# Attention phase: score lead ramped from 72 to 104 tiles, larger p0 ring, deeper inverse-sum ring, SBUF layout repacked

A Trainium2 kernel in raw Bass, reviewed for correctness before it was run.

## The reference

~~~python
import math
import jax
import jax.numpy as jnp
from jax import lax
import numpy as np
D_MODEL = 1024
BATCH = 1
SEQ = 2048
DEPTH = 1
N_MIXERS = 2
N_DIFF_LAYERS = (DEPTH + N_MIXERS - 1) // N_MIXERS
N_RET_LAYERS = DEPTH // N_MIXERS
DIFF_HEADS = 8
DIFF_HEAD_DIM = D_MODEL // DIFF_HEADS // 2
DIFF_V_DIM = 2 * DIFF_HEAD_DIM
Q_BLOCK = 128
NUM_BUCKETS = 32
MAX_EXACT = NUM_BUCKETS // 2
MAX_DISTANCE = 128
RET_HEADS = 4
RET_QK_DIM = D_MODEL
RET_HEAD_DK = RET_QK_DIM // RET_HEADS
RET_V_DIM = 2 * D_MODEL
RET_HEAD_DV = RET_V_DIM // RET_HEADS
RET_CHUNK = 128
RET_IN_DIM = 2 * RET_QK_DIM + 2 * RET_V_DIM
N_GROUPS = 4
EXPERTS_PER_GROUP = 8
N_EXPERTS = N_GROUPS * EXPERTS_PER_GROUP
TOP_K_INNER = 2
EXPERT_FF = D_MODEL // 2
ROW_BLOCK = 128
RMS_EPS = 1e-6
SUBLN_EPS = 1e-5
kernel_name = "hybrid_diffattn_retnet_hmoe"
def rms_norm(x, g, eps=RMS_EPS):
    xf = x.astype(jnp.float32)
    y = xf * lax.rsqrt(jnp.mean(xf * xf, axis=-1, keepdims=True) + eps)
    return (y * g.astype(jnp.float32)).astype(x.dtype)
def t5_bucket(rel):
    n = jnp.maximum(rel, 0)
    is_small = n < MAX_EXACT
    nf = jnp.maximum(n, MAX_EXACT).astype(jnp.float32)
    large = MAX_EXACT + (jnp.log(nf / MAX_EXACT) / math.log(MAX_DISTANCE / MAX_EXACT)
                         * (NUM_BUCKETS - MAX_EXACT)).astype(jnp.int32)
    large = jnp.minimum(large, NUM_BUCKETS - 1)
    return jnp.where(is_small, n, large)
def diff_lambda_init(layer_idx):
    return 0.8 - 0.6 * math.exp(-0.3 * layer_idx)
def differential_attention(h, w_in, lam_qk, subln_g, w_out, rel_table, lambda_init):
    B, S, D = h.shape
    proj = h @ w_in
    q, k, v = jnp.split(proj, [D, 2 * D], axis=-1)
    q = q.reshape(B, S, DIFF_HEADS, 2, DIFF_HEAD_DIM).transpose(3, 0, 2, 1, 4)
    k = k.reshape(B, S, DIFF_HEADS, 2, DIFF_HEAD_DIM).transpose(3, 0, 2, 1, 4)
    v = v.reshape(B, S, DIFF_HEADS, DIFF_V_DIM).transpose(0, 2, 1, 3)
    lq = lam_qk.astype(jnp.float32)
    lam = (jnp.exp(jnp.sum(lq[0] * lq[1])) - jnp.exp(jnp.sum(lq[2] * lq[3]))
           + lambda_init)
    scale = DIFF_HEAD_DIM ** -0.5
    nb = S // Q_BLOCK
    qb = q.reshape(2, B, DIFF_HEADS, nb, Q_BLOCK, DIFF_HEAD_DIM).transpose(3, 0, 1, 2, 4, 5)
    kpos = jnp.arange(S)
    def block(args):
        qblk, bi = args
        qpos = bi * Q_BLOCK + jnp.arange(Q_BLOCK)
        rel = qpos[:, None] - kpos[None, :]
        bias = rel_table[t5_bucket(rel)].transpose(2, 0, 1).astype(jnp.float32)
        s = jnp.einsum('ibhqd,ibhkd->ibhqk', qblk, k).astype(jnp.float32) * scale + bias
        s = jnp.where(rel >= 0, s, -jnp.inf)
        p = jax.nn.softmax(s, axis=-1)
        a = p[0] - lam * p[1]
        return jnp.einsum('bhqk,bhkd->bhqd', a.astype(v.dtype), v)
    o = lax.map(block, (qb, jnp.arange(nb)))
    o = o.transpose(1, 0, 3, 2, 4).reshape(B, S, DIFF_HEADS, DIFF_V_DIM)
    o = rms_norm(o, subln_g, SUBLN_EPS) * (1.0 - lambda_init)
    return o.reshape(B, S, D) @ w_out
def rotate_every_two(x):
    x1 = x[..., ::2]
    x2 = x[..., 1::2]
    return jnp.stack((-x2, x1), axis=-1).reshape(x.shape)
def retention_chunkwise(q, k, v):
    B, H, S, DK = q.shape
    DV = v.shape[-1]
    C = RET_CHUNK
    N = S // C
    log_gamma = jnp.log(1.0 - 2.0 ** (-5.0 - jnp.arange(H, dtype=jnp.float32)))
    pos = jnp.arange(C, dtype=jnp.float32)
    dist = pos[:, None] - pos[None, :]
    inner_decay = jnp.where(dist[None] >= 0,
                            jnp.exp(jnp.maximum(dist, 0.0)[None] * log_gamma[:, None, None]),
                            0.0)
    q_decay = jnp.exp((pos + 1.0)[None] * log_gamma[:, None])
    k_decay = jnp.exp((C - 1.0 - pos)[None] * log_gamma[:, None])
    chunk_decay = jnp.exp(C * log_gamma)
    qc = q.reshape(B, H, N, C, DK)
    kc = k.reshape(B, H, N, C, DK)
    vc = v.reshape(B, H, N, C, DV)
    scores = jnp.einsum('bhncd,bhnmd->bhncm', qc, kc) * inner_decay[None, :, None]
    inner = jnp.einsum('bhncm,bhnmv->bhncv', scores, vc)
    def step(state, xs):
        qn, kn, vn = xs
        cross = jnp.einsum('bhcd,bhdv->bhcv', qn * q_decay[None, :, :, None], state)
        state = (state * chunk_decay[None, :, None, None]
                 + jnp.einsum('bhcd,bhcv->bhdv', kn * k_decay[None, :, :, None], vn))
        return state, cross
    xs = (qc.transpose(2, 0, 1, 3, 4), kc.transpose(2, 0, 1, 3, 4), vc.transpose(2, 0, 1, 3, 4))
    _, cross = lax.scan(step, jnp.zeros((B, H, DK, DV), jnp.float32), xs)
    cross = cross.transpose(1, 2, 0, 3, 4)
    return (inner + cross).reshape(B, H, S, DV)
def retention(h, w_in, w_out):
    B, S, D = h.shape
    proj = h @ w_in
    q, k, v, g = jnp.split(proj, [RET_QK_DIM, 2 * RET_QK_DIM, 2 * RET_QK_DIM + RET_V_DIM], axis=-1)
    q = q.reshape(B, S, RET_HEADS, RET_HEAD_DK).transpose(0, 2, 1, 3).astype(jnp.float32)
    k = k.reshape(B, S, RET_HEADS, RET_HEAD_DK).transpose(0, 2, 1, 3).astype(jnp.float32)
    k = k * (RET_HEAD_DK ** -0.5)
    v = v.reshape(B, S, RET_HEADS, RET_HEAD_DV).transpose(0, 2, 1, 3).astype(jnp.float32)
    angle = 1.0 / (10000.0 ** jnp.linspace(0.0, 1.0, RET_HEAD_DK // 2, dtype=jnp.float32))
    angle = jnp.repeat(angle, 2)
    phase = jnp.arange(S, dtype=jnp.float32)[:, None] * angle[None, :]
    sin, cos = jnp.sin(phase), jnp.cos(phase)
    q = q * cos + rotate_every_two(q) * sin
    k = k * cos + rotate_every_two(k) * sin
    o = retention_chunkwise(q, k, v)
    o = o * lax.rsqrt(jnp.mean(o * o, axis=-1, keepdims=True) + RMS_EPS)
    o = o.transpose(0, 2, 1, 3).reshape(B, S, RET_V_DIM).astype(h.dtype)
    o = jax.nn.silu(g) * o
    return o @ w_out
def hierarchical_moe(h, w_group, b_group, w_expert, b_expert, w_gate, w_up, w_down):
    B, S, D = h.shape
    T = B * S
    ht = h.reshape(T, D)
    tok = jnp.arange(T)
    g_probs = jax.nn.softmax((ht @ w_group + b_group).astype(jnp.float32), axis=-1)
    g_idx = jnp.argmax(g_probs, axis=-1)
    g_p = jnp.max(g_probs, axis=-1)
    e_logits = (ht @ w_expert + b_expert).astype(jnp.float32).reshape(T, N_GROUPS, EXPERTS_PER_GROUP)
    e_sel = e_logits[tok, g_idx]
    top_v, top_i = lax.top_k(e_sel, TOP_K_INNER)
    top_w = jax.nn.softmax(top_v, axis=-1) * g_p[:, None]
    expert_id = (g_idx[:, None] * EXPERTS_PER_GROUP + top_i).reshape(-1)
    weight = top_w.reshape(-1)
    token = jnp.repeat(tok, TOP_K_INNER)
    order = jnp.argsort(expert_id)
    s_e, s_tok, s_w = expert_id[order], token[order], weight[order]
    counts = jnp.zeros((N_EXPERTS,), jnp.int32).at[expert_id].add(1)
    padded = ((counts + ROW_BLOCK - 1) // ROW_BLOCK) * ROW_BLOCK
    pad_end = jnp.cumsum(padded)
    pad_start = pad_end - padded
    start = jnp.cumsum(counts) - counts
    n_assign = T * TOP_K_INNER
    dest = pad_start[s_e] + (jnp.arange(n_assign) - start[s_e])
    n_blocks = (n_assign + ROW_BLOCK - 1) // ROW_BLOCK + N_EXPERTS
    n_rows = n_blocks * ROW_BLOCK
    row_tok = jnp.zeros((n_rows,), jnp.int32).at[dest].set(s_tok.astype(jnp.int32))
    row_w = jnp.zeros((n_rows,), jnp.float32).at[dest].set(s_w)
    block_e = jnp.clip(jnp.searchsorted(pad_end, jnp.arange(n_blocks) * ROW_BLOCK, side='right'),
                       0, N_EXPERTS - 1)
    xr = ht[row_tok].reshape(n_blocks, ROW_BLOCK, D)
    def expert_block(args):
        xb, e = args
        return (jax.nn.silu(xb @ w_gate[e]) * (xb @ w_up[e])) @ w_down[e]
    yr = lax.map(expert_block, (xr, block_e)).reshape(n_rows, D)
    y = jnp.zeros((T, D), h.dtype).at[row_tok].add(yr * row_w[:, None].astype(h.dtype))
    return y.reshape(B, S, D)
def setup_inputs(seed: int = 0) -> dict:
    key = jax.random.key(seed)
    ks = jax.random.split(key, 20)
    def nrm(k, shape, scale):
        return jax.random.normal(k, shape, jnp.float32) * scale
    return {
        "x": nrm(ks[0], (BATCH, SEQ, D_MODEL), 1.0),
        "rel_bias_table": nrm(ks[1], (NUM_BUCKETS, DIFF_HEADS), 0.2),
        "norm_mix": 1.0 + nrm(ks[2], (DEPTH, D_MODEL), 0.01),
        "norm_ffn": 1.0 + nrm(ks[3], (DEPTH, D_MODEL), 0.01),
        "norm_final": 1.0 + nrm(ks[4], (D_MODEL,), 0.01),
        "diff_w_in": nrm(ks[5], (N_DIFF_LAYERS, D_MODEL, 3 * D_MODEL), D_MODEL ** -0.5),
        "diff_lambda_qk": nrm(ks[6], (N_DIFF_LAYERS, 4, DIFF_HEAD_DIM), 0.1),
        "diff_subln": 1.0 + nrm(ks[7], (N_DIFF_LAYERS, DIFF_V_DIM), 0.01),
        "diff_w_out": nrm(ks[8], (N_DIFF_LAYERS, D_MODEL, D_MODEL), D_MODEL ** -0.5),
        "ret_w_in": nrm(ks[9], (N_RET_LAYERS, D_MODEL, RET_IN_DIM), D_MODEL ** -0.5),
        "ret_w_out": nrm(ks[10], (N_RET_LAYERS, RET_V_DIM, D_MODEL), RET_V_DIM ** -0.5),
        "moe_w_group": nrm(ks[11], (DEPTH, D_MODEL, N_GROUPS), D_MODEL ** -0.5),
        "moe_b_group": nrm(ks[12], (DEPTH, N_GROUPS), 0.01),
        "moe_w_expert": nrm(ks[13], (DEPTH, D_MODEL, N_EXPERTS), D_MODEL ** -0.5),
        "moe_b_expert": nrm(ks[14], (DEPTH, N_EXPERTS), 0.01),
        "moe_w_gate": nrm(ks[15], (DEPTH, N_EXPERTS, D_MODEL, EXPERT_FF), D_MODEL ** -0.5),
        "moe_w_up": nrm(ks[16], (DEPTH, N_EXPERTS, D_MODEL, EXPERT_FF), D_MODEL ** -0.5),
        "moe_w_down": nrm(ks[17], (DEPTH, N_EXPERTS, EXPERT_FF, D_MODEL), EXPERT_FF ** -0.5),
    }
def reference(x, rel_bias_table, norm_mix, norm_ffn, norm_final, diff_w_in, diff_lambda_qk,
              diff_subln, diff_w_out, ret_w_in, ret_w_out, moe_w_group, moe_b_group,
              moe_w_expert, moe_b_expert, moe_w_gate, moe_w_up, moe_w_down):
    for i in range(DEPTH):
        hn = rms_norm(x, norm_mix[i])
        j = i // N_MIXERS
        if i % N_MIXERS == 0:
            mix = differential_attention(hn, diff_w_in[j], diff_lambda_qk[j], diff_subln[j],
                                         diff_w_out[j], rel_bias_table, diff_lambda_init(i))
        else:
            mix = retention(hn, ret_w_in[j], ret_w_out[j])
        x = x + mix
        x = x + hierarchical_moe(rms_norm(x, norm_ffn[i]), moe_w_group[i], moe_b_group[i],
                                 moe_w_expert[i], moe_b_expert[i], moe_w_gate[i],
                                 moe_w_up[i], moe_w_down[i])
    return rms_norm(x, norm_final)
_drawn_inputs = setup_inputs
def setup_inputs(seed=0):
    import zlib
    import numpy as np
    out = dict(_drawn_inputs(seed))
    spreads = {}
    factors = {'norm_mix': 3.012,
     'norm_ffn': 3.744,
     'norm_final': 5.755,
     'diff_subln': 3.761,
     'moe_b_group': 7.57,
     'moe_b_expert': 4.816}
    for name, (base, spread) in spreads.items():
        noise = np.random.default_rng([zlib.crc32(name.encode()), seed]).standard_normal(out[name].shape)
        drawn = base * np.exp(spread * noise) if base else spread * noise
        out[name] = jnp.asarray(drawn.astype(out[name].dtype))
    for name, factor in factors.items():
        out[name] = (out[name] * factor).astype(out[name].dtype)
    return out
~~~

## The kernel before

This version passed the check below.

Parts that the change does not touch are left out, as marked.

~~~python
from contextlib import ExitStack
import concourse.bass as bass
from concourse import mybir
F32 = mybir.dt.float32
F32R = mybir.dt.float32r
I32 = mybir.dt.int32
U32 = mybir.dt.uint32
ALU = mybir.AluOpType
ACT = mybir.ActivationFunctionType
AX = mybir.AxisListType
P = 128
SEQ = 2048
D = 1024
TILES = SEQ // P
KC = D // P
HEADS = 8
HALF = 64
NEG = -1e30
LOWEST = -3e38
LAMBDA_INIT = 0.8 - 0.6
POOL_NOT = 20
def gate(eng, sem, value, passed):
    eng.wait_ge(sem, value)
    eng.sem_inc(passed, 1)
FIRST_QUAD = 2
# ... lines 26 to 31 left out
def project(nc, io, keep, scratch, sem):
    GROUPS = SEQ // 512
    WB = 256
    QKB = 2 * D // WB
    VB = D // WB
    BLOCKS = QKB + VB
    x_rows = io["x"].rearrange("o (t p) d -> (o t) p d", p=P)
    w_rows = io["diff_w_in"].rearrange("o (c p) n -> p (o c) n", p=P)
    with ExitStack() as ctx:
        def sb(name, shape, dt=F32):
            return ctx.enter_context(nc.sbuf_tensor(name, shape, dt))
# ... lines 43 to 57 left out
        ps = ctx.enter_context(nc.psum_tensor("ps1", [P, 8, 512], F32))
# ... lines 59 to 61 left out
        g_in, eps_set, w_in, w_split = s("g_in"), s("eps_set"), s("w_in"), s("w_split")
        squared, rooted, inverted, normed = s("squared"), s("rooted"), s("inverted"), s("normed")
        turned, hn_hi, hn_lo = s("turned"), s("hn_hi"), s("hn_lo")
        filled, out_hi, out_lo, w_hi_set = s("filled"), s("out_hi"), s("out_lo"), s("w_hi_set")
# ... lines 66 to 71 left out
        BANKS = 8
        MEASURED = 6
        TURNED0, HN_LO0, NORMED0, INVERTED0, SQUARED0 = 4, 2, 1, 1, 1
        QK_FILLS = QKB * BANKS
        V_FILLS = VB * TILES
# ... lines 77 to 142 left out
        def _(act):
            act.sem_inc(squared, 1)
            act.wait_ge(eps_set, 1)
            def measure(t):
# ... lines 147 to 151 left out
                if i == 3:
                    act.wait_ge(squared, t + 1 + SQUARED0)
                    if g >= 2:
                        act.wait_ge(inverted, g - 1 + INVERTED0)
                    nc.scalar.activation(root[:, g % 2, :], sumsq[:, g % 2, :], ACT.Sqrt, bias=eps[:, 0:1],
                                         scale=1.0 / D).then_inc(rooted, 1)
# ... lines 158 to 178 left out
        def _(dve):
            dve.sem_inc(out_lo, BANKS)
            dve.sem_inc(hn_lo, 2)
            for one in [w_split, inverted, normed, *stored]:
                dve.sem_inc(one, 1)
            dve.wait_ge(flipped, 1)
            nc.vector.tensor_copy(z0[:, :], ps[0:HEADS, 5, 0:1]).then_inc(z_set, 1)
            dve.wait_ge(z_set, 1)
            nc.vector.tensor_scalar(z[:, 0:2 * P], ps[0:HEADS, 5, 0:2 * P], z0[:, 0:1], HALF ** 0.5,
                                    ALU.subtract, ALU.mult).then_inc(z_set, 1)
            dve.wait_ge(z_set, 2)
            nc.vector.memset(z[:, 2 * P:3 * P], NEG).then_inc(z_set, 1)
            dve.wait_ge(g_in, 16)
            def scale(t):
                g, i = t // 4, t % 4
                if i == 0:
                    dve.wait_ge(rooted, g + 1)
                    if g >= 2:
                        dve.wait_ge(normed, (g - 1) * 4 + NORMED0)
                    nc.vector.reciprocal(rstd[:, g % 2, :], root[:, g % 2, :]).then_inc(inverted, 1)
                    dve.wait_ge(inverted, g + 1 + INVERTED0)
                nc.vector.scalar_tensor_tensor(out=x_tile(g, i), in0=x_tile(g, i), scalar=rstd[:, g % 2, i:i + 1],
                                               in1=g_row[:, :], op0=ALU.mult, op1=ALU.mult).then_inc(normed, 1)
            def split(b, slot, freed=None):
                dve.wait_ge(w_in, b * 16 + 16)
# ... lines 204 to 233 left out
        def _(pe):
# ... lines 235 to 249 left out
            TERMS = ((w_lo, hnT_hi), (w_hi, hnT_lo), (w_hi, hnT_hi))
# ... lines 251 to 256 left out
            mm.then_inc(flipped, 1)
            pe.wait_ge(hn_lo, TILES + 2)
            with pe.Fori(0, QKB // 2) as b2:
                for half in range(2):
                    pe.wait_ge(w_split, b2 * 2 + (half + 2))
                    for n in range(8):
                        if half == 0 and n == 2:
                            pe.wait_ge(z_set, 7)
                        pe.wait_ge(out_lo, b2 * 16 + (half * 8 + n + 1))
                        k = 0
                        for w, h in TERMS:
                            for c in range(KC):
                                mm = pe.matmul(ps[:, n, :], w[:, half, c, (n // 4) * P:(n // 4 + 1) * P],
                                               h[:, c, (n % 4) * 512:(n % 4 + 1) * 512], start=k == 0, stop=k == 23)
                                k += 1
                        mm.then_inc(filled, 1)
            with pe.Fori(0, VB // 2) as b2:
                for half in range(2):
                    pe.wait_ge(w_split, b2 * 2 + (QKB + half + 2))
                    for n in range(TILES):
                        pe.wait_ge(out_lo, b2 * (2 * TILES) + (QK_FILLS + half * TILES + n + 1))
                        k = 0
                        for w, h in TERMS:
                            for c in range(KC):
                                mm = pe.matmul(ps[:, n % 8, 0:WB], h[:, c, n * P:(n + 1) * P], w[:, half, c, :],
                                               start=k == 0, stop=k == 23)
                                k += 1
                        mm.then_inc(filled, 1)
def attend(nc, io, keep, scratch, sem):
    SCALE = HALF ** -0.5
    NEAR = 2 * P
    WIDE = 1024
    QUADS = (FIRST_QUAD, 0, 3, 1)
    LEAD = 72
    P0, P1 = 70 * 256, 24 * 256
    A_RING, V_LAG = 4, 2
    quads = [(h, j) for h in range(HEADS) for j in QUADS]
    rows = [(g, 4 * j + a) for g, (h, j) in enumerate(quads) for a in range(4)]
    pieces = []
    for r, (g, i) in enumerate(rows):
        w = (i + 1) * P
        for m in range(2):
            head = WIDE // 2 if w <= 3 * WIDE // 2 else WIDE
            for k0, n in [(0, w)] if w <= WIDE else [(0, head), (head, w - head)]:
                pieces.append((r, m, k0, n))
    units = [(g, k) for g, (h, j) in enumerate(quads) for k in range(4 * j + 4)]
    NG, NR, NC, NU = len(quads), len(rows), len(pieces), len(units)
    first_piece = [min(c for c in range(NC) if pieces[c][0] == r) for r in range(NR)]
    last_piece = [max(c for c in range(NC) if pieces[c][0] == r) for r in range(NR)]
    first_unit = [min(u for u in range(NU) if units[u][0] == g) for g in range(NG)]
    last_unit = [max(u for u in range(NU) if units[u][0] == g) for g in range(NG)]
    def tiles(u):
        g, k = units[u]
        return 4 - max(0, k - 4 * quads[g][1])
    BEGIN, END = -LEAD // 4, NU + 8
    slots, c, scored_cost, turned_cost = {}, 0, 0.0, 4 * BEGIN
    for n in range(BEGIN, END):
        start = c
        while c < NC and scored_cost < turned_cost + LEAD:
            scored_cost += pieces[c][3] / (2 * P)
            c += 1
        slots[n] = range(start, c)
        turned_cost += tiles(n) if 0 <= n < NU else 4
    slot_of = {c: n for n, cs in slots.items() for c in cs}
    def ring(capacity):
        at, live, offsets, frees, freed = 0, [], [], [], -1
        for r, (g, i) in enumerate(rows):
            w = (i + 1) * P
            if at + w > capacity:
                at = 0
            while any(o < at + w and at < o + n for _, o, n in live):
                freed = live.pop(0)[0]
            live.append((r, at, w))
            offsets.append(at)
            frees.append(freed)
            at += w
        return offsets, frees
    p0_at, p0_frees = ring(P0)
    p1_at, p1_frees = ring(P1)
    exps, soon, e_slot = {}, [], {}
    for n in range(BEGIN, END):
        soon += [(r, m) for r in range(NR) if slot_of[last_piece[r]] == n - 1 for m in range(2)]
        spent = 0
        exps[n] = []
        while soon and (spent < 640 or n >= NU):
            r, m = soon.pop(0)
            exps[n].append((r, m))
            spent += (rows[r][1] + 1) * P // 2 + 128
            e_slot[r] = n
    coefs = {n: [r for r in range(NR) if e_slot[r] == n - 1] for n in range(BEGIN, END)}
    turns, turn_of = [], {}
    for n in range(BEGIN, END):
        if 0 <= n < NU:
            turn_of["T", n] = len(turns)
            turns.append(("T", n))
        for g in range(NG):
            if last_unit[g] + V_LAG + 2 == n:
                turn_of["U", g] = len(turns)
                turns.append(("U", g))
    with ExitStack() as ctx:
        def sb(name, shape, dt=F32):
            return ctx.enter_context(nc.sbuf_tensor(name, shape, dt))
        k_st = (keep["k0"], sb("k_st", [P, 2, SEQ], F32R))
        v_st = sb("v_st", [P, 2, TILES, P])
        p0_ring = sb("p0_ring", [P, P0])
        p1_ring = keep["p1_ring"]
        aT = sb("aT", [P, A_RING, 512])
        oT = sb("oT", [P, 512])
        o_sb = sb("o_sb", [P, 2, 4, P])
        sb("gap", [P, 3072])
        sb("q_first_place", [P, 2, 2, 512], F32R)
        q_st = (keep["q_first"], sb("q_second", [P, 2, 2, 512], F32R))
        sb("near_place", [P, 2, NEAR])
        near = keep["near_both"]
        top = sb("top", [P, 4, 2, 3])
        shift = sb("shift", [P, 8, 2])
        sums = sb("sums", [P, 8, 2])
        inv = sb("inv", [P, 16, 2])
        coef = sb("coef", [P, 8, 1])
        lq = sb("lq", [P, 4, HALF])
        dots = sb("dots", [P, 2])
        nil = sb("nil", [P, D // 4])
        edots = sb("edots", [P, 2])
        neg_lam = sb("neg_lam", [P, 1])
        ps_s = ctx.enter_context(nc.psum_tensor("ps_s", [P, 2, WIDE], F32))
        ps_t = ctx.enter_context(nc.psum_tensor("ps_t", [P, 2, 512], F32))
        ps_o = ctx.enter_context(nc.psum_tensor("ps_o", [P, 2, 512], F32))
        ident = keep["ident"]
        s = lambda name: sem("b_" + name)
        k_in, v_in, q_in = ([s(f"{n}{k}") for k in range(2)] for n in ("k_in", "v_in", "q_in"))
        scored, taken, peaked, raised = s("scored"), s("taken"), s("peaked"), s("raised")
        inverted, coefed, scaled, mixed = s("inverted"), s("coefed"), s("scaled"), s("mixed")
        turned, t_out, summed = s("turned"), s("t_out"), s("summed")
        oT_set, o_set = s("oT_set"), s("o_set")
        o_out = [s("o_out0"), s("o_out1")]
        lq_in, dotted, lam_set = s("lq_in"), s("dotted"), s("lam_set")
        nil_set, nil_out, wo_in = s("nil_set"), s("nil_out"), s("wo_in")
        passed = sem("passed")
        block = ctx.enter_context(nc.Block())
        def p0(r, k0, k1):
            return p0_ring[:, p0_at[r] + k0:p0_at[r] + k1]
        def p1(r, k0, k1):
            return p1_ring[:, p1_at[r] + k0:p1_at[r] + k1]
        def load_k(eng, h):
            for hl in range(2):
                eng.dma_start(k_st[h % 2][hl * HALF:(hl + 1) * HALF].bitcast(F32),
                              scratch["qk"][HEADS + h, hl].rearrange("(m d) t -> d m t", m=2)).then_inc(k_in[h % 2], 16)
        def load_near(eng, h):
            eng.dma_start(near[:, h % 2, :], scratch["near"][h]).then_inc(k_in[h % 2], 16)
        def load_v(eng, h):
            eng.dma_start(v_st[:, h % 2], scratch["v"][h].rearrange("t p e -> p t e")).then_inc(v_in[h % 2], 16)
# ... lines 408 to 411 left out
        def _(sp):
# ... lines 413 to 420 left out
            for dump in (scratch["h2"], scratch["x2"]):
                sp.dma_start(dump[SEQ:SEQ + P].rearrange("p (k d) -> p k d", k=4),
                             nil[:, :].unsqueeze(1).to_broadcast([P, 4, D // 4])).then_inc(nil_out, 16)
            for n in range(BEGIN, END):
                for g in range(2, NG):
                    if slot_of[last_piece[4 * (g - 2) + 3]] + 1 == n:
# ... lines 427 to 436 left out
                for g in range(NG):
                    if last_unit[g] + V_LAG + 4 == n:
                        h, j = quads[g]
                        gate(sp, o_set, g + 1, passed)
                        sp.dma_start(scratch["o"][j * 512:(j + 1) * 512, h * P:(h + 1) * P].rearrange("(a p) e -> p a e", a=4),
                                     o_sb[:, g % 2]).then_inc(o_out[g % 2], 16)
                if n == NU:
                    gate(sp, mixed, NR, passed)
                    sp.dma_start(keep["wo_raw"], io["diff_w_out"].rearrange("o (c p) n -> p (o c) n", p=P)
# ... lines 446 to 450 left out
        def _(pool):
            pool.memset(nil[:, :], 0.0).then_inc(nil_set, 1)
            for r, (g, i) in enumerate(rows):
                w = (i + 1) * P
                pool.wait_ge(coefed, r + 1)
                pool.tensor_scalar(p1(r, 0, w), p1(r, 0, w), coef[:, r % 8, :], 0.0, ALU.mult, ALU.add).then_inc(scaled, 1)
                pool.wait_ge(scaled, r + 1)
                pool.tensor_tensor(p0(r, 0, w), p0(r, 0, w), p1(r, 0, w), ALU.add).then_inc(mixed, 1)
        @block.scalar
        def _(act):
            act.wait_ge(dotted, 2)
            nc.scalar.activation(edots[:, :], dots[:, :], ACT.Exp).then_inc(lam_set, 1)
            for n in range(BEGIN, END):
                if 0 <= n < NU:
                    a0 = 4 - tiles(n)
                    act.wait_ge(turned, turn_of["T", n] + 1)
# ... lines 467 to 476 left out
                for r, m in exps[n]:
                    act.wait_ge(peaked, r + 1)
                    p = (p0, p1)[m](r, 0, (rows[r][1] + 1) * P)
                    nc.scalar.activation(p, p, ACT.Exp, bias=shift[:, r % 8, m:m + 1],
                                         accum_out=sums[:, r % 8, m:m + 1]).then_inc(raised, 1)
        @block.vector
        def _(dve):
            dve.wait_ge(lq_in, 16)
            for k in range(2):
                nc.vector.tensor_tensor_reduce(lq[:, 2 * k, :], lq[:, 2 * k, :], lq[:, 2 * k + 1, :], 1.0, 0.0,
                                               ALU.mult, ALU.add, dots[:, k:k + 1]).then_inc(dotted, 1)
            def set_lambda():
                dve.wait_ge(lam_set, 1)
# ... lines 490 to 492 left out
            def take(c):
# ... lines 494 to 496 left out
                last = k0 + n == (i + 1) * P
                n_near = min(n, NEAR) if last else 0
                far = n - n_near
                if c == first_piece[r]:
                    if r % 16 == 0:
                        dve.wait_ge(k_in[h % 2], 48 * (h // 2 + 1))
                    if p0_frees[r] >= 0:
                        dve.wait_ge(turned, turn_of["T", last_unit[rows[p0_frees[r]][0]]] + 1)
                    if p1_frees[r] >= 0:
                        dve.wait_ge(mixed, p1_frees[r] + 1)
                p = (p0, p1)[m]
                dve.wait_ge(scored, c + 1)
                if far:
                    col = 0 if not last else 1
                    ins = nc.vector.tensor_scalar(p(r, k0, k0 + far), ps_s[:, c % 2, 0:far], SCALE, None,
                                                  ALU.mult, ALU.max, accum_out=top[:, r % 4, m, col:col + 1])
                if n_near:
                    ins = nc.vector.tensor_tensor_reduce(
                        p(r, k0 + far, k0 + n), ps_s[:, c % 2, far:n], near[:, h % 2, NEAR - n_near:NEAR],
                        SCALE, LOWEST, ALU.add, ALU.max, top[:, r % 4, m, 2:3])
                ins.then_inc(taken, 1)
            def peaks(r):
                i = rows[r][1]
                first = 0 if i >= 8 else 1 if i >= 2 else 2
                if r >= 8:
                    dve.wait_ge(raised, 2 * (r - 8) + 2)
                dve.wait_ge(taken, last_piece[r] + 1)
                nc.vector.tensor_reduce(shift[:, r % 8, :], top[:, r % 4, :, first:3], AX.X, ALU.max,
                                        negate=True).then_inc(peaked, 1)
            def weigh(r):
                if r == 0:
                    set_lambda()
                dve.wait_ge(raised, 2 * r + 2)
                nc.vector.reciprocal(inv[:, r % 16, :], sums[:, r % 8, :]).then_inc(inverted, 1)
                if r >= 8:
                    dve.wait_ge(scaled, r - 7)
                dve.wait_ge(inverted, r + 1)
                nc.vector.scalar_tensor_tensor(out=coef[:, r % 8, :], in0=sums[:, r % 8, 0:1], scalar=neg_lam[:, 0:1],
                                               in1=inv[:, r % 16, 1:2], op0=ALU.mult, op1=ALU.mult).then_inc(coefed, 1)
            def out(g):
                t = turn_of["U", g]
                dve.wait_ge(turned, t + 1)
                if g >= 2:
                    dve.wait_ge(o_out[g % 2], 16 * (g // 2))
                r = 4 * g % 16
                nc.vector.tensor_tensor(o_sb[:, g % 2], ps_t[:, t % 2, :].rearrange("p (a e) -> p a e", a=4),
                                        inv[:, r:r + 4, 0:1].to_broadcast([P, 4, P]), ALU.mult).then_inc(o_set, 1)
            for n in range(BEGIN, END):
                for c in slots[n]:
                    take(c)
                    if c == last_piece[pieces[c][0]]:
                        peaks(pieces[c][0])
                for g in range(NG):
                    if last_unit[g] + V_LAG + 2 == n:
                        out(g)
                for r in coefs[n]:
                    weigh(r)
        @block.tensor
        def _(pe):
            def score(c):
                r, m, k0, n = pieces[c]
                g, i = rows[r]
                h = quads[g][0]
                if c == first_piece[r]:
                    if r % 16 == 0:
                        pe.wait_ge(k_in[h % 2], 48 * (h // 2 + 1))
                    if r % 4 == 0:
                        pe.wait_ge(q_in[g % 2], 64 * (g // 2 + 1))
                if c >= 2:
                    pe.wait_ge(taken, c - 1)
                a = i % 4
                for j in range(0, n, 512):
                    e = min(512, n - j)
                    for hl in (1, 0):
                        mm = pe.matmul(ps_s[:, c % 2, j:j + e], q_st[g % 2][:, hl, m, a * P:(a + 1) * P],
                                       k_st[h % 2][:, m, k0 + j:k0 + j + e], start=hl == 1, stop=hl == 0)
                mm.then_inc(scored, 1)
            def ps_t_free(t):
# ... lines 575 to 602 left out
            def turn_back(g):
# ... lines 604 to 608 left out
                mm.then_inc(turned, 1)
            for n in range(BEGIN, END):
                for c in slots[n]:
                    score(c)
                if 0 <= n < NU:
                    turn(n)
                if 0 <= n - V_LAG < NU:
                    add_v(n - V_LAG)
                for g in range(NG):
                    if last_unit[g] + V_LAG + 2 == n:
                        turn_back(g)
EXPERTS = 32
GROUPS_E = 4
PER_GROUP = EXPERTS // GROUPS_E
FF = 512
FC = FF // P
ROUTES = GROUPS_E + EXPERTS
SLOTS = EXPERTS * SEQ + P
BLOCKS_MAX = 2 * SEQ // P + EXPERTS
COLS = 8
GS, DS = 4, 2
GC, DC = KC // GS, FC // DS
# ... lines 631 to 636 left out
def mix_and_route(nc, io, keep, scratch, sem):
    with ExitStack() as ctx:
        def sb(name, shape, dt=F32):
            return ctx.enter_context(nc.sbuf_tensor(name, shape, dt))
# ... lines 641 to 687 left out
        ps_a = ctx.enter_context(nc.psum_tensor("ps_a", [P, D], F32))
        ps_b = ctx.enter_context(nc.psum_tensor("ps_b", [P, D], F32))
        ps_c = ctx.enter_context(nc.psum_tensor("ps_c", [P, D], F32))
        ps_d = ctx.enter_context(nc.psum_tensor("ps_d", [P, 512], F32))
        ps_e = ctx.enter_context(nc.psum_tensor("ps_e", [P, 512], F32))
# ... lines 693 to 698 left out
        const_in, made, gain_in, gain_set, index_set = (
            s("const_in"), s("made"), s("gain_in"), s("gain_set"), s("index_set"))
        squared, summed, rooted, inverted, normed = (s(n) for n in ("squared", "summed", "rooted", "inverted", "normed"))
        turned, oT_hi_set, oT_lo_set, projected, x2_set = (s(n) for n in ("turned", "oT_hi", "oT_lo", "projected", "x2"))
        squared2, rooted2, inverted2, h2_set = (s(n) for n in ("squared2", "rooted2", "inverted2", "h2"))
# ... lines 704 to 714 left out
        DEEP = 5
        def steps(eng, step, after_first=None, before_loop=None):
            for n in range(DEEP):
                step(n, n % 2, n)
                if n == 0 and after_first:
                    after_first()
            if before_loop:
# ... lines 722 to 833 left out
        def _(dve):
# ... lines 835 to 843 left out
            dve.wait_ge(gain_in, 16)
            nc.vector.tensor_scalar(sub_gs[:, :], sub_g[:, :], 1.0 - LAMBDA_INIT, None, ALU.mult).then_inc(gain_set, 1)
            dve.wait_ge(made, 10)
            nc.vector.tensor_scalar(empty[:, :, 0], lanes[:, :], P - 1, SEQ, ALU.bitwise_and, ALU.bitwise_or
# ... lines 848 to 863 left out
            def step(n, par, at):
                if has(at, 2):
# ... lines 866 to 869 left out
                    dve.wait_ge(rooted2, t + (1 + ROOTED2_0))
                    nc.vector.reciprocal(ri2[:, :], rt2[:, :]).then_inc(inverted2, 1)
                    dve.wait_ge(inverted2, t + 1)
                    dve.wait_ge(h2_out[par], uses(t, par) + OUT0)
                    nc.vector.scalar_tensor_tensor(out=h2[:, par, :], in0=x2[:, par, :], scalar=ri2[:, 0:1],
                                                   in1=g2_row[:, :], op0=ALU.mult, op1=ALU.mult).then_inc(h2_set, 1)
                if has(at, 0):
                    dve.wait_ge(squared, n + 1)
                    nc.vector.tensor_reduce(ssh[:, :], sq[:, :].rearrange("p (h e) -> p h e", h=HEADS), AX.X,
                                            ALU.add).then_inc(summed, 1)
                    dve.wait_ge(rooted, n + 1)
                    nc.vector.reciprocal(rih[:, :], rth[:, :]).then_inc(inverted, 1)
                    dve.wait_ge(inverted, n + 1)
                    ot = o_t[:, par, :].rearrange("p (h e) -> p h e", h=HEADS)
                    nc.vector.tensor_tensor(ot, ot, rih[:, :].unsqueeze(2).to_broadcast([P, HEADS, P]),
                                            ALU.mult).then_inc(normed, 1)
                if has(at, 4):
                    choose(n - 4, par)
                if has(at, 5):
                    place(n - 5, 1 - par)
                if has(at, 0):
                    dve.wait_ge(oT_hi_set, n + 1)
                    nc.vector.scalar_tensor_tensor(out=oT_lo[:, par, :], in0=ps_a[:, :], scalar=sub_gs[:, 0:1],
                                                   in1=oT_hi[:, par, :].bitcast(F32), op0=ALU.mult,
                                                   op1=ALU.subtract).then_inc(oT_lo_set, 1)
            def choose(t, q):
# ... lines 896 to 898 left out
                link(nc.vector.tensor_tensor(le[:, :], ps_d[:, GROUPS_E:ROUTES], b_r[:, GROUPS_E:], ALU.add), True)
                link(nc.vector.max(gm[:, :], lg[:, :]), True)
                link(nc.vector.max_index(gi[:, :], gm[:, :], lg[:, :]))
                link(nc.vector.tensor_copy(gf[:, :], gi[:, 0:1]))
                nc.vector.tensor_scalar(g8[:, :], gf[:, :], float(PER_GROUP), None, ALU.mult)
                nc.vector.tensor_scalar(x5[:, q, 0:GROUPS_E], lg[:, 0:GROUPS_E], gm[:, 0:1], None, ALU.subtract)
                link(nc.vector.tensor_scalar(gmask[:, :], iota_ef[:, 0:GROUPS_E], gf[:, 0:1], None, ALU.is_equal))
                by_group = lambda a: a.rearrange("p (g j) -> p g j", g=GROUPS_E)
                link(nc.vector.tensor_tensor(by_group(em[:, :]), by_group(le[:, :]),
                                             gmask[:, :].unsqueeze(2).to_broadcast([P, GROUPS_E, PER_GROUP]), ALU.mult))
                link(nc.vector.tensor_reduce(es[:, :], em[:, :].rearrange("p (g j) -> p j g", g=GROUPS_E), AX.X, ALU.add), True)
                link(nc.vector.max(ev[:, :], es[:, :]), True)
                nc.vector.tensor_tensor(x5[:, q, 4:5], ev[:, 1:2], ev[:, 0:1], ALU.subtract)
                link(nc.vector.max_index(ei[:, :], ev[:, :], es[:, :]))
# ... lines 913 to 917 left out
            def place(t, q):
                link = chain(placed, t * 9)
                dve.wait_ge(ranked, t + 1)
                for j in range(2):
                    gate(dve, ranked, t + 1, passed)
                    link(nc.vector.tensor_tensor_reduce(junk[:, j, :], own[:, q, j, :], ps_e[:, 0:EXPERTS], 1.0, 0.0,
                                                        ALU.mult, ALU.add, rank[:, q, j:j + 1]))
                link(nc.vector.scalar_tensor_tensor(out=slot_f[:, :], in0=eid[:, q, :], scalar=float(SEQ),
                                                    in1=rank[:, q, :], op0=ALU.mult, op1=ALU.add))
                link(nc.vector.tensor_scalar(tok_f[:, 0:1], tok_f[:, 0:1], float(P), None, ALU.add))
                gate(dve, exped, t + 1, passed)
                link(nc.vector.tensor_reduce(e_sum[:, :], e5[:, q, 0:GROUPS_E], AX.X, ALU.add))
                link(nc.vector.scalar_tensor_tensor(out=den[:, :], in0=e5[:, q, 4:5], scalar=1.0, in1=e_sum[:, :],
                                                    op0=ALU.add, op1=ALU.mult))
                dve.wait_ge(freed, t + (FREED0 - 1))
                weight = tokw[:, q, :, 1].bitcast(F32)
                link(nc.vector.reciprocal(weight[:, 0:1], den[:, :]))
                link(nc.vector.tensor_tensor(weight[:, 1:2], weight[:, 0:1], e5[:, q, 4:5], ALU.mult))
                nc.vector.tensor_copy(tokw[:, q, :, 0], tok_f[:, 0:1].to_broadcast([P, 2]))
                link(nc.vector.tensor_tensor(before[:, :], before[:, :], both[:, q, :], ALU.add))
# ... lines 938 to 948 left out
            link(nc.vector.tensor_scalar(nb_i[:, :], cnt_i[:, :], P.bit_length() - 1, None, ALU.logical_shift_right))
            link(nc.vector.tensor_scalar(nb[:, :], nb_i[:, :], 1.0, None, ALU.max))
            link(nc.vector.tensor_tensor_scan(upto[:, :], one_e[:, :], nb[:, :], 0.0, ALU.mult, ALU.add))
            link(nc.vector.tensor_tensor(start[:, :], upto[:, :], nb[:, :], ALU.subtract))
            nc.vector.tensor_copy(tabf[:, 4:5], upto[:, EXPERTS - 1:EXPERTS])
            nc.vector.tensor_scalar(tabf[:, 7:8], upto[:, EXPERTS - 1:EXPERTS], -2.0, None, ALU.add)
            link(nc.vector.tensor_scalar(cmp[:, :], start[:, :], iota_pf[:, 0:1], None, ALU.is_le))
            link(nc.vector.tensor_reduce(tabf[:, 0:1], cmp[:, :], AX.X, ALU.add))
            link(nc.vector.tensor_tensor(cmp[:, :], cmp[:, :], start[:, :], ALU.mult))
            link(nc.vector.tensor_reduce(tabf[:, 5:6], cmp[:, :], AX.X, ALU.max))
            link(nc.vector.tensor_scalar(cmp[:, :], start[:, :], iota_pf[:, 0:1], None, ALU.is_equal))
            link(nc.vector.tensor_reduce(tabf[:, 3:4], cmp[:, :], AX.X, ALU.max))
            link(nc.vector.tensor_scalar(cmp[:, :], start[:, :], iota_pf[:, 0:1], 1.0, ALU.subtract, ALU.is_equal))
            link(nc.vector.tensor_reduce(tabf[:, 2:3], cmp[:, :], AX.X, ALU.max))
            link(nc.vector.tensor_scalar(tabf[:, 0:1], tabf[:, 0:1], -1.0, None, ALU.add))
            link(nc.vector.tensor_tensor(tabf[:, 6:7], iota_pf[:, 0:1], tabf[:, 5:6], ALU.subtract))
            link(nc.vector.tensor_scalar(tabf[:, 6:7], tabf[:, 6:7], float(P), None, ALU.mult))
            link(nc.vector.scalar_tensor_tensor(out=tabf[:, 1:2], in0=tabf[:, 0:1], scalar=float(SEQ), in1=tabf[:, 6:7],
                                                op0=ALU.mult, op1=ALU.add))
            link(nc.vector.tensor_copy(tabi[:, :], tabf[:, :]))
            nc.vector.tensor_scalar(tabi[:, 5:6], tabi[:, 0:1], 1, 1, ALU.bitwise_and, ALU.bitwise_xor).then_inc(tab_set, 1)
# ... lines 970 to 1023 left out
def run_experts(nc, io, keep, scratch, sem):
    with ExitStack() as ctx:
        def sb(name, shape, dt=F32):
            return ctx.enter_context(nc.sbuf_tensor(name, shape, dt, align_bytes=64))
        ctx.enter_context(nc.sbuf_tensor("gu_place", [P, 2, GS, GC, 2, FF], F32))
# ... lines 1029 to 1043 left out
        ps_x = ctx.enter_context(nc.psum_tensor("ps_x", [P, D], F32))
        ps_g = ctx.enter_context(nc.psum_tensor("ps_g", [P, 2, FF], F32))
        ps_h = ctx.enter_context(nc.psum_tensor("ps_h", [P, FF], F32))
        ps_y = ctx.enter_context(nc.psum_tensor("ps_y", [P, D], F32))
# ... lines 1048 to 1059 left out
        EARLY, LATE = range(GS // 4), range(GS // 4, GS)
        COL_EXPERT, COL_LIST, COL_NEXT, COL_FIRST, COL_BLOCKS, COL_HALF, COL_MOST = 0, 1, 2, 3, 4, 5, 7
# ... lines 1062 to 1175 left out
        def _(dve):
# ... lines 1177 to 1197 left out
            def iteration(b, first):
# ... lines 1199 to 1206 left out
                dve.wait_ge(act_set, b + 1)
                nc.vector.tensor_tensor(hid[:, :], act_g[:, :], ps_g[:, 1, :], ALU.mult).then_inc(hid_set, 1)
                x_low(b + 1)
                with dve.If(more > 0):
# ... lines 1211 to 1228 left out
        def _(pe):
# ... lines 1230 to 1238 left out
            def gate_up(b, ahead=None):
                pe.wait_ge(x_lo_set, b + 1)
                for c in range(KC):
                    if c == KC // 2 and ahead is not None:
                        turn_x(ahead)
                    if c % GC == 0:
                        pe.wait_ge(gu_ready, b * GS + (c // GC + 1))
                    cs = slice(c * P, (c + 1) * P)
                    for k, (x, w) in enumerate(((xT_lo, gu_hi), (xT_hi, gu_lo), (xT_hi, gu_hi))):
                        for half in range(2):
                            mm = pe.matmul(ps_g[:, half, :], x[:, cs], w[:, c, half, :], start=c == 0 and k == 0,
                                           stop=c == KC - 1 and k == 2)
                    if c % GC == GC - 1:
                        mm.then_inc(gu_used, 1)
# ... lines 1253 to 1257 left out
            def down(k):
                pe.wait_ge(h_lo_set, k + H_LO0)
                pe.wait_ge(y_taken, k + (Y_TAKEN0 - 1))
                for f in range(FC):
# ... lines 1262 to 1264 left out
                    for term, (h, w) in enumerate(((hT_lo, d_hi), (hT_hi, d_lo), (hT_hi, d_hi))):
                        for half in range(2):
                            hs = slice(half * 512, (half + 1) * 512)
                            mm = pe.matmul(ps_y[:, hs], h[:, fs], w[:, f, hs], start=f == 0 and term == 0,
                                           stop=f == FC - 1 and term == 2)
                    if f % DC == DC - 1:
# ... lines 1271 to 1280 left out
def finish(nc, io, keep, scratch, sem, out):
    with ExitStack() as ctx:
        def sb(name, shape, dt=F32):
            return ctx.enter_context(nc.sbuf_tensor(name, shape, dt))
# ... lines 1285 to 1291 left out
        GROUPS = (0, 1, 2, 2, 3, 3, 3, 3, 4, 4, 4, 4, 5, 5, 5, 5)
# ... lines 1293 to 1322 left out
        def _(dve):
            dve.wait_ge(g_in, 16)
            for t in range(TILES):
                dve.wait_ge(rooted, t + 1)
                nc.vector.reciprocal(ri[:, t:t + 1], rt[:, t:t + 1]).then_inc(inverted, 1)
                dve.wait_ge(inverted, t + 1)
                nc.vector.scalar_tensor_tensor(out=acc[:, t, :], in0=acc[:, t, :], scalar=ri[:, t:t + 1], in1=g_row[:, :],
                                               op0=ALU.mult, op1=ALU.mult).then_inc(done, 1)
def build(nc, io, out):
    with ExitStack() as ctx:
        sems = {}
        def sem(name):
            if name not in sems:
                sems[name] = ctx.enter_context(nc.semaphore(name))
            return sems[name]
        def sb(name, shape, dt=F32):
            return ctx.enter_context(nc.sbuf_tensor(name, shape, dt))
        keep = {"ident": sb("ident", [P, P]), "ident_set": sem("ident_set")}
        scratch = {
            "qk": nc.dram_tensor("qk", (2 * HEADS, 2, P, SEQ), F32).ap(),
            "v": nc.dram_tensor("v", (HEADS, TILES, P, P), F32).ap(),
            "z": nc.dram_tensor("z_rows", (HEADS, 3 * P), F32).ap(),
            "near": nc.dram_tensor("near_rows", (HEADS, P, 2 * P), F32).ap(),
            "o": nc.dram_tensor("o_rows", (SEQ, D), F32).ap(),
            "x2": nc.dram_tensor("x2_rows", (SEQ + P, D), F32).ap(),
            "h2": nc.dram_tensor("h2_rows", (SEQ + P, D), F32).ap(),
            "slots": nc.dram_tensor("slots", (SLOTS, 2), I32).ap(),
            "tab": nc.dram_tensor("tab", (P, COLS), I32).ap(),
        }
        ctx.enter_context(nc.sbuf_tensor("edge", [P, 24], F32, side="right"))
        p1 = ctx.enter_context(ExitStack())
        with nc.sbuf_tensor("w_raw", [P, KC, D // 4], F32, side="right") as w_raw:
            with nc.sbuf_tensor("stage", [P, 4, D], F32R, side="right") as stage:
                keep["w_raw"], keep["stage"] = w_raw, stage
        keep["p1_ring"] = p1.enter_context(nc.sbuf_tensor("p1_ring", [P, 24 * 256], F32, side="right"))
        with nc.sbuf_tensor("xt", [P, 4, D], F32, side="right") as xt:
            keep["xt"] = xt
        k0 = ctx.enter_context(ExitStack())
        keep["k0"] = k0.enter_context(nc.sbuf_tensor("k0", [P, 2, SEQ], F32R, side="right"))
        with nc.sbuf_tensor("hn_place", [P, 2, KC, SEQ], F32):
            with nc.sbuf_tensor("q_first", [P, 2, 2, 512], F32R) as q_first:
                keep["q_first"] = q_first
                with nc.sbuf_tensor("w_place", [P, 2, D], F32):
                    with nc.sbuf_tensor("near_both", [P, 2, 2 * P], F32) as near_both:
# ... lines 1367 to 1371 left out
        with nc.sbuf_tensor("gu_raw", [P, 2, GS, GC, 2, FF], F32) as gu_raw:
            keep["gu_raw"] = gu_raw
        with nc.sbuf_tensor("gu_first", [P, GS, GC, 2, FF], F32):
# ... lines 1375 to 1378 left out
_INS = ["x", "rel_bias_table", "norm_mix", "norm_ffn", "norm_final", "diff_w_in", "diff_lambda_qk", "diff_subln",
# ... lines 1380 to 1390 left out
def kernel(**inputs):
# ... lines 1392 to 1396 left out
    for name in _INS:
        a = np.ascontiguousarray(inputs[name])
        arrays["in_" + name] = a
        io[name] = nc.dram_tensor("in_" + name, a.shape, mybir.dt.from_np(a.dtype), kind="ExternalInput").ap()
    a = distance_buckets()
    arrays["in_bucket_of_distance"] = a
    io["bucket_of_distance"] = nc.dram_tensor("in_bucket_of_distance", a.shape, F32, kind="ExternalInput").ap()
    out = nc.dram_tensor("out", (1, SEQ, D), F32, kind="ExternalOutput").ap()
# ... lines 1405 to 1407 left out
~~~

## The change

The change lets the scoring and softmax side of differential attention run further ahead of the transpose and value matmuls. The lead starts at 72 tiles and grows by one per slot up to 104. The p0 ring grows from 70 to 86 blocks of 256 columns, using the space of the old filler and of `o_sb`, which moves behind `near_place`. `inv` gets 32 row entries instead of 16, so that inverse sums survive the longer distance between `weigh` and `out`.

~~~diff
--- before.py
+++ after.py
@@ -286,10 +286,10 @@
     SCALE = HALF ** -0.5
     NEAR = 2 * P
     WIDE = 1024
     QUADS = (FIRST_QUAD, 0, 3, 1)
-    LEAD = 72
-    P0, P1 = 70 * 256, 24 * 256
+    LEAD0, LEAD = 72, 104
+    P0, P1 = 86 * 256, 24 * 256
     A_RING, V_LAG = 4, 2
     quads = [(h, j) for h in range(HEADS) for j in QUADS]
     rows = [(g, 4 * j + a) for g, (h, j) in enumerate(quads) for a in range(4)]
     pieces = []
@@ -307,13 +307,13 @@
     last_unit = [max(u for u in range(NU) if units[u][0] == g) for g in range(NG)]
     def tiles(u):
         g, k = units[u]
         return 4 - max(0, k - 4 * quads[g][1])
-    BEGIN, END = -LEAD // 4, NU + 8
+    BEGIN, END = -LEAD0 // 4, NU + 8
     slots, c, scored_cost, turned_cost = {}, 0, 0.0, 4 * BEGIN
     for n in range(BEGIN, END):
         start = c
-        while c < NC and scored_cost < turned_cost + LEAD:
+        while c < NC and scored_cost < turned_cost + min(LEAD, LEAD0 + max(0, n)):
             scored_cost += pieces[c][3] / (2 * P)
             c += 1
         slots[n] = range(start, c)
         turned_cost += tiles(n) if 0 <= n < NU else 4
@@ -361,18 +361,17 @@
         p0_ring = sb("p0_ring", [P, P0])
         p1_ring = keep["p1_ring"]
         aT = sb("aT", [P, A_RING, 512])
         oT = sb("oT", [P, 512])
-        o_sb = sb("o_sb", [P, 2, 4, P])
-        sb("gap", [P, 3072])
         sb("q_first_place", [P, 2, 2, 512], F32R)
         q_st = (keep["q_first"], sb("q_second", [P, 2, 2, 512], F32R))
         sb("near_place", [P, 2, NEAR])
         near = keep["near_both"]
+        o_sb = sb("o_sb", [P, 2, 4, P])
         top = sb("top", [P, 4, 2, 3])
         shift = sb("shift", [P, 8, 2])
         sums = sb("sums", [P, 8, 2])
-        inv = sb("inv", [P, 16, 2])
+        inv = sb("inv", [P, 32, 2])
         coef = sb("coef", [P, 8, 1])
         lq = sb("lq", [P, 4, HALF])
         dots = sb("dots", [P, 2])
         nil = sb("nil", [P, D // 4])
@@ -526,20 +525,20 @@
             def weigh(r):
                 if r == 0:
                     set_lambda()
                 dve.wait_ge(raised, 2 * r + 2)
-                nc.vector.reciprocal(inv[:, r % 16, :], sums[:, r % 8, :]).then_inc(inverted, 1)
+                nc.vector.reciprocal(inv[:, r % 32, :], sums[:, r % 8, :]).then_inc(inverted, 1)
                 if r >= 8:
                     dve.wait_ge(scaled, r - 7)
                 dve.wait_ge(inverted, r + 1)
                 nc.vector.scalar_tensor_tensor(out=coef[:, r % 8, :], in0=sums[:, r % 8, 0:1], scalar=neg_lam[:, 0:1],
-                                               in1=inv[:, r % 16, 1:2], op0=ALU.mult, op1=ALU.mult).then_inc(coefed, 1)
+                                               in1=inv[:, r % 32, 1:2], op0=ALU.mult, op1=ALU.mult).then_inc(coefed, 1)
             def out(g):
                 t = turn_of["U", g]
                 dve.wait_ge(turned, t + 1)
                 if g >= 2:
                     dve.wait_ge(o_out[g % 2], 16 * (g // 2))
-                r = 4 * g % 16
+                r = 4 * g % 32
                 nc.vector.tensor_tensor(o_sb[:, g % 2], ps_t[:, t % 2, :].rearrange("p (a e) -> p a e", a=4),
                                         inv[:, r:r + 4, 0:1].to_broadcast([P, 4, P]), ALU.mult).then_inc(o_set, 1)
             for n in range(BEGIN, END):
                 for c in slots[n]:
~~~

## The check

The check is the build for the chip, then a run in the instruction-level simulator with its race detector on. The run must end, and the outputs must be finite and agree with the reference within bounds. The ways it can end:

A. it passes
B. a data race: two accesses to the same memory (SBUF, PSUM or DRAM) that nothing orders, a PSUM bank conflict among them
C. a semaphore race: a wait that different increments can meet, or an increment or clear that is not ordered with a wait and can change what the wait sees
D. deadlock or hang: instructions wait on each other for ever, whether the build finds the cycle, the simulator stops, or the run times out
E. NaN or inf turns up in an output or on the way
F. wrong values: finite, but they differ from the reference by more than the check allows
G. a read of memory that was never written or still holds another tile's data, or an access out of bounds
H. the build refuses the kernel: no space, an operand or instruction that the hardware rules do not allow, or a check of the builder such as low-precision accumulation
I. the chip stops the program with an error

## The review, before the run

Tiles below are 128 columns. Rows of one head have 9–12, 1–4, 13–16 and 5–8 tiles, 136 in all, and a head has 40 units.

**Fixed addresses.** `q_first` and `near_both` are filled across phases, so their placeholders must stay put.
- Before: k 16 + v 16 + p0 70 + aT 8 + oT 2 + o_sb 4 + gap 12 = 128 KiB.
- After: 16 + 16 + 86 + 8 + 2 = 128 KiB. `q_first_place`, `q_second` and `near_place` are unmoved.
- The left side ends near 153 KiB and the right side holds about 40 KiB. The total of about 193 KiB is under the roughly 208 KiB usable that the Trainium skill's SBUF page gives. `project` already needs over 200 KiB (hn 128, split weights 32, right side 40).

**p0 ring, the place of least trust.** `take` waits for `turned` of the freed row's quad. If that unit's slot is not before the taking slot, PE can stall on `taken` before it reaches the turn, and the kernel then deadlocks. The slack, capacity minus lead, is 68 tiles both before (140 − 72) and now (172 − 104), but the wrap points move.
- Replaying `ring(P0)`, the first wrap is row 19 at offset 0. It frees row 1 (last unit 11) and is taken in slot 22.
- Row 26 frees row 8: unit 31 against slot 33.
- Row 42 frees row 24: 71 against 73. Rows 58, 74, 90, 106 and 122 keep the same margin of two slots (111/113, 151/153, 191/193, 231/233, 271/273).
- The odd wrap at row 98, which skips past row 78 and frees row 80, gives 211 against 216.
- No row reaches equality.

**p1 ring.** Its layout is unchanged and repeats every 16 rows, but the ramp scores five tiles per slot. `weigh` of the freed row sits at the end of slot `e_slot + 1` and must precede the take.
- Row 11 frees row 8: weigh 1, take 5.
- Row 12 frees row 9: 4, 8.
- Row 25 frees row 19: 26, 29.
- Row 27 frees row 24: 31, 37.
- Row 41 frees row 35: 64, 68.
- The smallest margin is three slots, and from about slot 32 the pattern repeats every 40.

**Eight-row rings (`shift`, `sums`, `coef`).** `peaks(r+8)` must come after `weigh(r)` in DVE order, or ACT may overwrite `sums` too soon. The exp backlog behind the short rows clears quickly: rows 20–23 get `e_slot` 26, 27, 27, 28. Tight pairs are row 15 weighed at 17 against row 23 peaking at 26, and row 16 weighed at 20 against row 24 peaking at 28. All are ordered. `top` has four rows, written and read by DVE in order.

**`inv`.** The quad of rows 8–11 is read by `out` in slot 35, while row 24 is weighed in slot 31. Sixteen entries would therefore be overwritten; 32 are enough, since row 40 is weighed in slot 70. All three row indices and `r = 4 * g % 32` were changed together, and `r:r + 4` stays within 32.

**PE turns.** `turn(n)` needs its quad mixed. Quad 2 starts at unit 16 with its last weigh in slot 10; quad 6 starts at 56 with its last weigh in 44. The increments and totals of `scored`, `taken`, `turned`, `raised` and `mixed` are unchanged.

**Loads and stores.** A q buffer reloads one slot after the last score of quad g−2. The tightest ramp case is SP slot 24 for a use in slot 26. The o stores depend only on units, which have not moved. `o_sb` reuse still waits on `o_out`. The part of the SP body that loads k and v is not shown, but a wait on the units of head h−2, which last used the same buffer, still resolves under the new slots.

**Phase edges.** `nil` now reaches slightly further into what was probably `project`'s split-weight space. The block boundary must order that, as it already does for p0, k and v over the old hn storage. The `wo_raw` load still waits for `mixed` at NR.

**Numerics and PSUM.** Operands, per-row arithmetic, matmul order within a piece and bank rotation `c % 2`, `t % 2` are untouched.

Chances: A 88%, B 3%, C 1%, D 4%, E 0.5%, F 1%, G 1%, H 1%, I 0.5%.

Forecast: A.

## The result

The version passed the check. It also gave the right result on a Trainium2 chip.

## An earlier try

An earlier version of this change failed with a data race:

~~~text
RaceCondition: Single-core race (core 0)
READ(near_both) without proper synchronization with prior op WRITE(q_second) that updates b_q_in1 to 48, but this READ only waited on b_q_in1 >= 0. The prior op is SDMA packets on HWDGE queue of SP (qSPDynamicHW) engines 0,1,2,3,4,5,6,7,8,9,10,11,12,13,14,15 (#160 on engine 0).
Prior Instruction I-2355 :  SP DMACopy out=[dt.float32@q_second_set+1024:[[2048, 64], [512, 2], [1, 512]]] in=[dt.float32@qk_set+262144:[[2048, 64], [131072, 2], [1, 512]]] queue=qSPDynamicHW mode=Copy oob_is_err=True cce_op=AluOpType.bypass single_packet=False ant_dge_precooked=False  update:S[b_q_in1]+=16
Current Instruction I-4787 : DVE TENSOR_TENSOR_REDUCE_ADD_MAX out=[dt.float32@p0_ring_set+896:[[22016, 128], [1, 256]], dt.float32@top_set+2:[[24, 128], [1, 1]]] in=[dt.float32@ps_s_set+1408:[[2048, 128], [1, 256]], dt.float32@near_both_set:[[512, 128], [1, 256]], -300000000000000000000000000000000000000, 0.125] isa_opcode=174 verify=True op_name=TENSOR_TENSOR_REDUCE_ADD_MAX rd1_en=True subdim=0 shape=CustomDveShape.TTSS imm2=0.0 row=2 perf_max=0 stateful=False 
~~~

From that version to this one:

~~~diff
--- before.py
+++ after.py
@@ -356,27 +356,27 @@
     with ExitStack() as ctx:
         def sb(name, shape, dt=F32):
             return ctx.enter_context(nc.sbuf_tensor(name, shape, dt))
         k_st = (keep["k0"], sb("k_st", [P, 2, SEQ], F32R))
         v_st = sb("v_st", [P, 2, TILES, P])
         p0_ring = sb("p0_ring", [P, P0])
         p1_ring = keep["p1_ring"]
         aT = sb("aT", [P, A_RING, 512])
         oT = sb("oT", [P, 512])
-        o_sb = sb("o_sb", [P, 2, 4, P])
         sb("q_first_place", [P, 2, 2, 512], F32R)
         q_st = (keep["q_first"], sb("q_second", [P, 2, 2, 512], F32R))
         sb("near_place", [P, 2, NEAR])
         near = keep["near_both"]
+        o_sb = sb("o_sb", [P, 2, 4, P])
         top = sb("top", [P, 4, 2, 3])
         shift = sb("shift", [P, 8, 2])
         sums = sb("sums", [P, 8, 2])
-        inv = sb("inv", [P, 16, 2])
+        inv = sb("inv", [P, 32, 2])
         coef = sb("coef", [P, 8, 1])
         lq = sb("lq", [P, 4, HALF])
         dots = sb("dots", [P, 2])
         nil = sb("nil", [P, D // 4])
         edots = sb("edots", [P, 2])
         neg_lam = sb("neg_lam", [P, 1])
         ps_s = ctx.enter_context(nc.psum_tensor("ps_s", [P, 2, WIDE], F32))
         ps_t = ctx.enter_context(nc.psum_tensor("ps_t", [P, 2, 512], F32))
         ps_o = ctx.enter_context(nc.psum_tensor("ps_o", [P, 2, 512], F32))
@@ -520,30 +520,30 @@
                 if r >= 8:
                     dve.wait_ge(raised, 2 * (r - 8) + 2)
                 dve.wait_ge(taken, last_piece[r] + 1)
                 nc.vector.tensor_reduce(shift[:, r % 8, :], top[:, r % 4, :, first:3], AX.X, ALU.max,
                                         negate=True).then_inc(peaked, 1)
             def weigh(r):
                 if r == 0:
                     set_lambda()
                 dve.wait_ge(raised, 2 * r + 2)
-                nc.vector.reciprocal(inv[:, r % 16, :], sums[:, r % 8, :]).then_inc(inverted, 1)
+                nc.vector.reciprocal(inv[:, r % 32, :], sums[:, r % 8, :]).then_inc(inverted, 1)
                 if r >= 8:
                     dve.wait_ge(scaled, r - 7)
                 dve.wait_ge(inverted, r + 1)
                 nc.vector.scalar_tensor_tensor(out=coef[:, r % 8, :], in0=sums[:, r % 8, 0:1], scalar=neg_lam[:, 0:1],
-                                               in1=inv[:, r % 16, 1:2], op0=ALU.mult, op1=ALU.mult).then_inc(coefed, 1)
+                                               in1=inv[:, r % 32, 1:2], op0=ALU.mult, op1=ALU.mult).then_inc(coefed, 1)
             def out(g):
                 t = turn_of["U", g]
                 dve.wait_ge(turned, t + 1)
                 if g >= 2:
                     dve.wait_ge(o_out[g % 2], 16 * (g // 2))
-                r = 4 * g % 16
+                r = 4 * g % 32
                 nc.vector.tensor_tensor(o_sb[:, g % 2], ps_t[:, t % 2, :].rearrange("p (a e) -> p a e", a=4),
                                         inv[:, r:r + 4, 0:1].to_broadcast([P, 4, P]), ALU.mult).then_inc(o_set, 1)
             for n in range(BEGIN, END):
                 for c in slots[n]:
                     take(c)
                     if c == last_piece[pieces[c][0]]:
                         peaks(pieces[c][0])
                 for g in range(NG):
                     if last_unit[g] + V_LAG + 2 == n:
~~~

## Which parts matter

Each of these was run through the same check:

- the change without its part at lines 530 to 530 (from `nc.vector.reciprocal(inv[:, r % 16, :], sums[:, r % 8, :]).then_inc(in`) of the kernel before: read memory that it had not written, or went out of bounds ("RuntimeError: Attempt to read data for sbuf tensor inv (id: 43) accessed memory that's potentially conflicting with /   - w_lo (line 42, ")
- the change without its part at lines 535 to 541 (from `in1=inv[:, r % 16, 1:2], op0=ALU.mult, op1=ALU.mult).then_inc(coefed, `) of the kernel before: failed with a data race ("RaceCondition: Single-core race (core 0) / WRITE(inv) without proper synchronization with prior op READ(inv) which is DVE instruction #473, but this WRITE is only synchronized with DVE instructions through #472. / Prior Instruction I-5361 : DVE TensorTensor wait:S[b_o_out0]>=32 out=[dt.float32@o_sb_set:[[1024, 128], [1, 512]]] in=[dt.float32@ps_t_set:[[1024, 128], [1, 512]], dt.float32@inv_set:[[64, 128], [2, 4], [0, 128]]] op=AluOpType.mult  update:S[b_o_set]++1")

## Why

**Addresses shared between phases.** `q_first` and `near_both` are allocated in `build` and reached through `keep`, so `attend` only reserves their places with `q_first_place` and `near_place`.
- In `build` the places start after `hn_place` (128 KiB per partition), so counted in KiB from its start: `q_first` at 128–136, then `w_place`, then `near_both` at 144–146.
- In `attend` the buffers ahead of `q_first_place` must therefore total 128 KiB. Before: 16 + 16 + 70 + 8 + 2 + 4 (`o_sb`) + 12 (`gap`). Now: 16 + 16 + 86 + 8 + 2.

The earlier try decides this point. It kept `o_sb` ahead of the placeholders, which makes 132 KiB. `q_second` then covered 140–148. The reported write starts at element 1024 of `q_second`, which is 144 KiB, and the reported read starts at the beginning of `near_both`. No semaphore links two buffers that are meant to be disjoint, so the detector named that pair. Moving `o_sb` behind `near` restores 128.

**`inv`.** `weigh` writes a row entry that `out` reads much later. Units per head are 12, 4, 16 and 8, so `out(2)` falls in slot 31 + 4 = 35. By the review's replay, row 24 is weighed in slot 31. Under `r % 16` it would land on row 8, which `out(2)` still needs. With 32 entries, row 8's place is next written by row 40, in slot 70 by that replay.

The WAR is also closed by a semaphore. `dve.wait_ge(o_out[g % 2], 16 * (g // 2))` in `out(4)`, slot 55, waits for a store that was itself gated on `o_set` from `out(2)`. So `out(2)` has finished before row 40 is weighed.

The two runs with a part left out show that writer and readers must use the same index.
- With the write left at `r % 16`, `weigh(16)` reads entry 16, which nothing has yet written through `inv`. The tool reported such a read of `inv`, and named `w_lo` as the tensor whose bytes it may have met.
- With the readers left at 16, the reported read waits for `b_o_out0` at 32, so it is `out(4)`, and it starts at entry 0 instead of 16. Entries 0–3 are written again by rows 32–35: by the same counting row 32 is weighed in slot 53, before that read in slot 55, and row 33 writes entry 1 in slot 57, after it. The tool found nothing in between that proves that read finished.

**p0 ring.** `take` waits for `turned` of the last unit of the freed row's quad. In each slot PE runs `score` before `turn`.
- 86 × 256 columns are 172 tiles. Row 19 wraps to 0 and frees row 1 (unit 11); it is taken in slot 22.
- Row 26 frees row 8 (unit 31). It starts at cost 215; the limit is 214 in slot 32 and 218 in slot 33, so it is taken in slot 33.
- Row 42 frees row 24 (unit 71) and is taken in slot 73.

In each case the turn lies in an earlier slot than the take.

A likely slip is to raise `LEAD` and leave `P0` at 70 × 256 (not run). Row 24 would then lie on row 8 and be taken in slot 26. DVE would wait there for the turn of unit 31. PE, in slot 27, would wait in `score` for `taken` of row 24's first piece. `turn(31)` comes later in PE's code, so both would stop.

**p1 ring and eight-row rings.** `dve.wait_ge(mixed, p1_frees[r] + 1)` and `dve.wait_ge(raised, 2 * (r - 8) + 2)` are unchanged, and the passing run covers the new slots.

**Not settled.** No run varied `LEAD`, the ramp or `P0` alone, so the two-slot margin of the p0 ring rests on counting. The earlier try also still had 16 `inv` entries, but its message concerns only the layout.

## On a chip

A simulator pass alone leaves open what a chip's own timing would do, but here the result states that this version also gave the right output on a Trainium2 chip. Nothing shown says how many chip runs there were.

## The review in hindsight

The forecast was right, and two steps decided it. The first was the sum "After: 16 + 16 + 86 + 8 + 2 = 128 KiB" with the remark that the placeholders "must stay put". The earlier try failed on exactly that, with a sum of 132. The second was "All three row indices and `r = 4 * g % 32` were changed together", which both runs with a part left out confirm. The p0 replay also holds when rows 19, 26 and 42 are counted again.

There is one real flaw. For `inv` the review stops at slot numbers: `out` in slot 35, row 40 weighed in slot 70. DVE program order alone does not satisfy the detector. The second run with a part left out reported a DVE write after a DVE read that comes earlier in code order. The missing step was the wait on `o_out` in a later `out`, which reaches back through the SP store and `o_set` to the earlier read. Both lines are printed. The same shortcut stands behind "written and read by DVE in order" for `top`; there `pe.wait_ge(taken, c - 1)` followed by `dve.wait_ge(scored, c + 1)` closes the gap, since every row has at least two pieces. For `sums` the next writer is ACT, which waits on `peaked`, so asking about DVE order was right there.

## What to carry to other kernels

When a buffer grows or moves in a phase that takes over addresses from another phase, add up the bytes ahead of every placeholder; a shift of 4 KiB was enough to put one buffer on top of another. When the producer is allowed to run further ahead, recount every ring between it and its last reader, and change all indices of a ring together. For reuse within one engine, name the wait or explicit drain that proves the old read finished: code order alone was reported as a race.
